# A change to a kernel

A Trainium2 kernel in raw Bass. Each change is traced through the code before it is run; then its result is given, and at the end why.

## The inputs

From the reference program:

~~~python
D_MODEL = 1024
BATCH = 1
SEQ = 256
DEPTH = 2
CHUNK = 64
D_HEAD = 64
QBLOCK = 128
ROPE_THETA = 10000.0
EPS = 1e-6
A_HEADS = 4
A_DV = 2 * D_HEAD
B_HEADS = 8
B_LOOKBACK = 8
B_BAND = (B_LOOKBACK + 1) * CHUNK
B_MAX_REL = 256
B_REL_SIZE = CHUNK + B_MAX_REL
C_HEADS = 4
C_DV = 2 * D_HEAD
N_BRANCH = 3
D_FF = 2816
A_QK = A_HEADS * 2 * D_HEAD
A_V = A_HEADS * A_DV
B_QKV = B_HEADS * D_HEAD
C_QK = C_HEADS * D_HEAD
C_V = C_HEADS * C_DV
SPLITS = (A_QK, A_QK, A_V, B_QKV, B_QKV, B_QKV, C_QK, C_QK, C_V, C_V, N_BRANCH * D_MODEL)
IN_COLS = sum(SPLITS)
DEPTH_2 = 1
GRID_W = 64
CTX_LEN = 256
D_MIX = D_MODEL
F_WIDTH = D_MIX // 4
N_FGROUPS = 4
FGROUP_DIM = F_WIDTH // N_FGROUPS
SSD_WIDTH = D_MIX - F_WIDTH
SSD_HEAD_DIM = 64
SSD_HEADS = SSD_WIDTH // SSD_HEAD_DIM
SSD_GROUPS = 4
HEADS_PER_GROUP = SSD_HEADS // SSD_GROUPS
D_STATE = 128
BC_WIDTH = SSD_GROUPS * D_STATE
CONV_DIM = SSD_WIDTH + 2 * BC_WIDTH
D_CONV = 7
CHUNK_2 = 128
XBC_OFF = F_WIDTH + SSD_WIDTH
def setup_inputs(seed=0):
    out = dict(first_inputs(seed))
    for name, value in second_inputs(seed + 1).items():
        if name != "x":
            out[name + "_2"] = value
    return out
def setup_inputs(seed=0):
    import zlib
    import numpy as np
    out = dict(_drawn_inputs(seed))
    spreads = {}
    factors = {'ffn1_norm': 3.332,
     'a_q_norm': 4.504,
     'a_k_norm': 4.52,
     'a_lambda_q1': 4.159,
     'a_subln': 4.328,
     'b_q_norm': 8.0,
     'b_k_norm': 8.0,
     'c_out_norm': 16.975,
     'ffn2_norm': 4.953,
     'b_ada_2': 13.679,
     'g_post_mix_2': 23.712,
     'g_post_ffn_2': 23.832,
     'conv_b_2': 46.529,
     'd_skip_2': 46.222,
     'g_ssd_2': 23.336,
     'a_lambda_q2': 3.685,
     'b_rel_bias': 3.731,
     'ctx_2': 8.0,
     'c_ctx_2': 7.156,
     'g_pre_mix_2': 7.481,
     'g_pre_ffn_2': 6.224,
     'a_log_2': 3.793}
    for name, (base, spread) in spreads.items():
        noise = np.random.default_rng([zlib.crc32(name.encode()), seed]).standard_normal(out[name].shape)
        drawn = base * np.exp(spread * noise) if base else spread * noise
        out[name] = __import__('jax').numpy.asarray(drawn.astype(out[name].dtype))
    for name, factor in factors.items():
        out[name] = (out[name] * factor).astype(out[name].dtype)
    return out
~~~

## The kernel

This version passes the check below. Parts that the changes do not touch are left out, as marked.

~~~python
import math
from contextlib import ExitStack
import numpy as np
import concourse.bass as bass
from concourse import mybir
F32 = mybir.dt.float32
F32R = mybir.dt.float32r
ALU = mybir.AluOpType
ACT = mybir.ActivationFunctionType
AX = mybir.AxisListType
P = 128
D = 1024
KT = D // P
S = 256
# ... lines 15 to 17 left out
FC = DFF // P
FI = FC // 2
# ... lines 20 to 23 left out
FFN_SLABS = 3 * FI
# ... lines 25 to 44 left out
def ada_of(f, i):
    return ADA_FFN * f + i - 2 if f < N_ADA // ADA_FFN and 2 <= i < 2 + ADA_FFN else None
ORDER = (("dt", 0), ("conv", 0), ("uz", 0), ("uz", 1), ("conv", 1), ("conv", 2), ("conv", 3), ("conv", 4), ("conv", 5),
# ... lines 48 to 50 left out
N_CTX = 6
# ... lines 52 to 54 left out
def weight_stream():
    after = {}
    for f in range(len(FFN_AT)):
        for i in range(1, FI):
            if ada_of(f, i) is not None:
                after[FFN_AT[f] + 3 * i - 1] = (True, ada_of(f, i))
            if ctx_of(f, i) is not None:
# ... lines 62 to 75 left out
def down_at(i):
    return 3 * i + 4 if i < FI - 1 else FFN_SLABS - 1
# ... lines 78 to 109 left out
RB = 258
def build_program(nc, t):
# ... lines 112 to 133 left out
    ones = sb("ones", [P, P])
# ... lines 135 to 137 left out
    sel = sb("sel", [P, 32])
# ... lines 139 to 266 left out
    ps = ctx.enter_context(nc.psum_tensor("ps", [P, 8, 512], F32))
# ... lines 268 to 286 left out
    gate_scaled, gate_evac, sig_ready, hid_ready, hid_hi_ready, hid_lo_ready = (
        sem(n) for n in ("gate_scaled", "gate_evac", "sig_ready", "hid_ready", "hid_hi_ready", "hid_lo_ready"))
# ... lines 289 to 303 left out
    dve_step = sem("dve_step")
# ... lines 305 to 307 left out
    mods_evac, mods_summed, rows_evac = sem("mods_evac"), sem("mods_summed"), sem("rows_evac")
# ... lines 309 to 313 left out
    cdt_done, csums_done, h0_ready = (
        sem(n) for n in ("cdt_done", "csums_done", "h0_ready"))
# ... lines 316 to 386 left out
    def _(pool):
# ... lines 388 to 427 left out
        for j in range(N_CTX):
# ... lines 429 to 431 left out
            for h in range(2):
                c = 2 * j + h
                if 1 <= c <= 10:
                    cols = slice(h * S, (h + 1) * S)
                    dst = cxs_t[:, c - 1, :] if c <= XC else cb_t[:, c - 1 - XC, :]
                    ins = pool.tensor_tensor(dst, cpost[:, j % 2, cols], ccex[:, j % 2, cols], ALU.mult)
# ... lines 438 to 479 left out
    def _(act):
# ... lines 481 to 501 left out
        def ada_evacuate(a, bank):
            ada_used(act, a)
            at_least(act, mods_summed, a)
            act.activation(ada_rows[:, :], ps[:, bank, 0:256], ACT.Copy).then_inc(rows_evac, 1)
# ... lines 506 to 515 left out
        def ffn(g0, f):
            def gate_sigmoid(i):
                act.wait_ge(gate_scaled, f * FI + i + 1)
                sigmoid(t_exp[:, :]).then_inc(sig_ready, 1)
            def hidden_hi(i):
                act.wait_ge(hid_ready, f * FI + i + 1)
# ... lines 522 to 526 left out
            def ctx_conv(i):
                bank = 6 - 2 * (i % 2)
                if ctx_of(f, i + 1) is not None:
                    cut_hi(CTX0 + ctx_of(f, i + 1))
                j = ctx_of(f, i)
                if j is not None:
                    cols = slice(0, S if j == N_CTX - 1 else 2 * S)
                    slab_used(act, CTX0 + j)
                    at_least(act, cconv_low, j - 1)
                    if j == 2:
                        act.wait_ge(cdt_done, 1)
                    act.activation(cpre[:, j % 2, cols], ps[:, bank, cols], ACT.Copy).then_inc(cpre_evac, 1)
# ... lines 539 to 548 left out
                if i == 8:
                    act.wait_ge(csums_done, 1)
                    act.activation(tail_c, ps[:, bank, 0:48], ACT.Exp).then_inc(tail_ready, 1)
            def ctx_tokens(i):
                bank = 6 - 2 * (i % 2)
# ... lines 554 to 557 left out
                for h in range(2):
                    c = 2 * j + h
                    if 1 <= c <= 10:
                        q = c - 1 if c <= XC else c - 1 - XC
                        dst = (cxs_tok if c <= XC else cb_tok)[:, :, q * P:(q + 1) * P]
                        ins = act.activation(dst, ps[:, bank, h * S:(h + 1) * S].rearrange("p (t n) -> p t n", n=P), ACT.Copy)
# ... lines 564 to 574 left out
            for i in range(1, FI):
                if ada_of(f, i) is not None:
                    ada_evacuate(ada_of(f, i), 6 - 2 * (i % 2))
# ... lines 578 to 589 left out
                if i < FI - 1:
# ... lines 591 to 593 left out
        act.dma_start(ones[:, :], t["ones"]).then_inc(ones_landed, 16)
# ... lines 595 to 811 left out
            if c in (9, 11, 13, 16, 18):
                tokens((9, 11, 13, 16, 18).index(c))
            if c in (10, 11, 12, 14, 15, 16):
                seg_exps((10, 11, 12, 14, 15, 16).index(c))
            if kind == "dt":
                wait_chunk(act, c)
                act.activation(dtT[0:24, :], ps[0:24, c % 4, 0:S], ACT.Copy).then_inc(dtT_ready, 1)
            elif kind == "conv":
                conv_base(j)
                if j >= 1:
                    conv_sigmoid(j - 1)
                if j == 1:
                    softplus_exp(1)
                if j == 2:
                    softplus_ln(1)
            else:
                wait_chunk(act, c)
                dst = u_t[:, j, :] if j < 2 else z_t[:, j - 2, :]
                act.activation(dst, ps[:, c % 4, 0:S], ACT.Copy).then_inc(uz_evac, 1)
            if c % 2 == 1 and 1 <= c // 2:
                cut_hi(b2 + c // 2 + 4)
            if c == 19:
                conv_sigmoid(NCONV - 1)
                z_sigmoid(0)
        cut_hi(b2 + WOUT20 + 3)
        z_sigmoid(1)
        z_sigmoid(2)
        slab_used(act, b2 + WOUT20 - 1)
        act.activation(hhi[:, 0:2, :], u_t[:, :, :], ACT.Copy).then_inc(ycat_hi_ready, 1)
        for j in range(XC // 2):
            act.wait_ge(y_gated, j + 1)
            act.activation(sq[:, 2 * j:2 * j + 2, :], z_t[:, 2 * j:2 * j + 2, :], ACT.Square).then_inc(sq2_ready, 1)
        rsqrt2(1)
        for j in range(1, 4):
            act.wait_ge(y_normed, j)
            act.activation(hhi[:, 2 * j:2 * j + 2, :], z_t[:, 2 * j - 2:2 * j, :], ACT.Copy).then_inc(ycat_hi_ready, 1)
        cut_hi(b2 + WOUT20 + 4)
        cut_hi(b2 + WOUT20 + 5)
        for j in range(4):
            slab_used(act, b2 + WOUT20 + j)
            act.activation(sq[:, 2 * j:2 * j + 2, :], ps[:, 4 + j, :], ACT.Square).then_inc(sq2_ready, 1)
        rsqrt2(2)
        cut_hi(b2 + FFN30 + 2)
        for j in range(4):
            act.wait_ge(x_mixed, 1 + j)
            act.activation(sq[:, 2 * j:2 * j + 2, :], xT[:, 2 * j:2 * j + 2, :], ACT.Square).then_inc(sq2_ready, 1)
        rsqrt2(3)
        for j in range(4):
            act.wait_ge(gx_ready, j + 1)
            act.activation(hhi[:, 2 * j:2 * j + 2, :], gx[:, j % 2, :], ACT.Copy).then_inc(h_hi_ready, 1)
        cut_hi(b2 + FFN30 + 3)
        ffn(b2 + FFN30, 2 * DEPTH)
        for j in range(4):
            if j < 3:
                act.wait_ge(acc_done, 3 * 2 * DEPTH + j + 1)
            else:
                slab_used(act, b2 + FFN30 + FFN_SLABS - 1)
            act.activation(sq[:, 2 * j:2 * j + 2, :], ps[:, j, :], ACT.Square).then_inc(sq2_ready, 1)
        rsqrt2(4)
    @block.tensor
    def _(pe):
        def weights(g):
            slot = PLACE[g] % NS
            pe.wait_ge(lo_done[slot], SPLITS[g])
            return slot
        def ada(a, bank):
            slot = ADA_PLACE[a] % NS
            pe.wait_ge(landed[slot], 16 * (ADA_PLACE[a] // NS + 1))
            if a == 0:
                pe.wait_ge(c_ready, 1)
            for j in range(2):
                for kk in range(4):
                    k = 4 * j + kk
                    ins = pe.matmul(ps[32 * kk:32 * kk + 32, bank, 0:256], c_pad[:, k, :], raw[:, slot, k * 256:(k + 1) * 256],
                                    start=(j == 0), stop=(j == 1), tile_position=(0, 32 * kk))
            ins.then_inc(used[slot], 1)
        def ada_sum(a, bank):
            pe.wait_ge(rows_evac, a + 1)
            cols = ada_rows[:, :].rearrange("p (m s n) -> p m s n", m=2, s=4)
            for q in range(4):
# ... lines 892 to 897 stand in the diff
            w_hi, w_lo = (w[:, slot, b * P:(b + 1) * P] for w in (whi, wlo))
            pe.matmul(out, w_hi, hi, start=start, stop=False, skip_group_check=skip)
            pe.matmul(out, w_lo, hi, start=False, stop=False, skip_group_check=skip)
            return pe.matmul(out, w_hi, lo, start=False, stop=stop, skip_group_check=skip)
        def token_sums(n, token_major):
            bank = 6 if token_major else 7
            if n == 0:
                pe.wait_ge(ones_landed, 16)
            pe.wait_ge(sq_added, n + 1)
            for k in range(2):
                ins = pe.matmul(ps[:, bank, 0:S], ones[:, :], sq[:, k, :], start=(k == 0), stop=(k == 1))
            if token_major:
                for tt in range(ST):
                    for k in range(2):
                        ins = pe.matmul(ps[:, bank, S + tt:S + tt + 1], sq[:, k, tt * P:(tt + 1) * P],
                                        ones[:, 0:1], start=(k == 0), stop=(k == 1))
            ins.then_inc(ssum_done, 1)
        def ffn(g0, f, n, h_hi, h_lo):
            def chunk(g, bank):
                slot = weights(g)
                for c in range(2):
                    for k in range(KT):
                        ins = block3(ps[:, bank, c * S:(c + 1) * S], slot, c * KT + k, h_hi[:, k, :],
                                     h_lo[:, k, :], start=(k == 0), stop=(k == KT - 1))
                ins.then_inc(used[slot], 1)
            def down(i):
                slot = weights(g0 + down_at(i))
                pe.wait_ge(hid_lo_ready, f * FI + i + 1)
                hi, lo = hid_hi[i % 2], hid_lo[i % 2]
                for k in range(2):
                    for m in range(KT):
                        ins = block3(ps[:, m // 2, (m % 2) * S:(m % 2 + 1) * S], slot, k * KT + m,
                                     hi[:, k, :], lo[:, k, :],
                                     start=(i == 0 and k == 0 and m % 2 == 0), stop=False, skip=True)
                ins.then_inc(used[slot], 1)
            def ctx_first(i):
                bank = 6 - 2 * (i % 2)
                j = ctx_of(f, i)
                if j is not None:
                    if j == 0:
                        pe.wait_ge(hc_lo_ready, 4)
                    slot = weights(CTX0 + j)
                    for c in range(1 if j == N_CTX - 1 else 2):
                        for k in range(KT):
                            ins = block3(ps[:, bank, c * S:(c + 1) * S], slot, c * KT + k, hhi[:, k, :], hlo[:, k, :],
                                         start=(k == 0), stop=(k == KT - 1))
                    ins.then_inc(used[slot], 1)
                if i == 8:
                    pe.wait_ge(dA_ready, 1)
                    pe.wait_ge(tables_landed, 16 * 3)
                    f_, b_ = slice(0, 12), slice(12, 24)
                    sums = (((GT, dAc[0][:, f_]), (ones[:, :], dAc[1][:, f_])), ((LT, dAc[0][:, b_]),),
                            ((GT, dAc[1][:, f_]),), ((LT, dAc[1][:, b_]), (ones[:, :], dAc[0][:, b_])))
                    for q, terms in enumerate(sums):
                        for t_, (lhs, rhs) in enumerate(terms):
                            ins = pe.matmul(ps[:, bank, 12 * q:12 * q + 12], lhs, rhs, start=(t_ == 0), stop=(t_ == len(terms) - 1))
                    ins.then_inc(csums_done, 1)
            def ctx_second(i):
                bank = 6 - 2 * (i % 2)
                if i == 3:
                    pe.wait_ge(cpre_evac, 2)
                    for tt in range(ST):
# ... lines 960 to 965 stand in the diff
                    if i == 8:
                        pe.wait_ge(tail_ready, 1)
                    pe.wait_ge(cconv_silu, j + 1)
                    for h in range(2):
                        c = 2 * j + h
                        if 1 <= c <= 10:
                            src = cxs_t[:, c - 1, :] if c <= XC else cb_t[:, c - 1 - XC, :]
                            for tt in range(ST):
                                ins = pe.transpose(ps[:, bank, h * S + tt * P:h * S + (tt + 1) * P],
                                                   src[:, tt * P:(tt + 1) * P], ident[:, :])
                    ins.then_inc(ctok_done, 1)
            def ctx_evacuated(i):
                if ctx_of(f, i) is not None:
                    pe.wait_ge(cpre_evac, i - 1)
                if i == 3:
                    pe.wait_ge(dt_abs, 1)
                if 5 <= i < 5 + N_CTX:
                    pe.wait_ge(ctok_ready, i - 4)
            at_least(pe, gate_evac, f * FI)
            at_least(pe, hid_ready, f * FI)
            for j in range(4):
                pe.wait_ge(h_lo_ready, 4 * n + j + 1)
                for half in range(2):
                    slot = weights(g0 + half) if j == 0 else PLACE[g0 + half] % NS
                    for c in range(2):
                        for k in (2 * j, 2 * j + 1):
                            ins = block3(ps[:, 4 + half, c * S:(c + 1) * S], slot, c * KT + k, h_hi[:, k, :], h_lo[:, k, :],
                                         start=(c == 0 and k == 0), stop=(k == KT - 1), skip=True)
                    if j == 3:
                        ins.then_inc(used[slot], 1)
            if f == 2:
                pe.wait_ge(csq_ready, 1)
                for k in range(2):
                    ins = pe.matmul(ps[:, 7, S:2 * S], ones[:, :], csq[:, k, :], start=(k == 0), stop=(k == 1))
# ... lines 1000 to 1017 stand in the diff
                if i >= 2:
                    pe.wait_ge(hid_ready, f * FI + i - 1)
                elif n < NF3:
                    pe.wait_ge(var_ready, n + 1)
# ... lines 1022 to 1029 stand in the diff
            slot = weights(g0 + down_at(FI - 1))
            pe.wait_ge(hid_lo_ready, f * FI + FI)
            hi, lo = hid_hi[(FI - 1) % 2], hid_lo[(FI - 1) % 2]
            for m in range(KT):
                for k in range(2):
                    ins = block3(ps[:, m // 2, (m % 2) * S:(m % 2 + 1) * S], slot, k * KT + m,
                                 hi[:, k, :], lo[:, k, :], start=False, stop=(k == 1), skip=True)
                if m % 2 == 1 and m < KT - 1:
                    ins.then_inc(acc_done, 1)
            ins.then_inc(used[slot], 1)
        for l in range(DEPTH):
            m = l * LAYER_SLABS
            n = 3 * l
            ffn(m, 2 * l, n, h1hi, h1lo)
            def group(g):
                if g >= 2:
                    pe.wait_ge(proj_evac, NGRP * l + g - 1)
                for half in range(2):
                    slot = weights(m + PROJ0 + 2 * g + half)
                    for kk in range(4):
                        k = 4 * half + kk
                        if g == 0 and kk % 2 == 0:
                            pe.wait_ge(h_lo_ready, 4 * (n + 1) + k // 2 + 1)
                        w_hi, w_lo = (w[:, slot, kk * 512:(kk + 1) * 512] for w in (whi, wlo))
                        for tt in range(ST):
                            out = ps[:, 2 * (g % 2) + tt, :]
                            h_hi, h_lo = (h[:, k, tt * P:(tt + 1) * P] for h in (h1hi, h1lo))
                            pe.matmul(out, h_hi, w_hi, start=(k == 0), stop=False)
                            pe.matmul(out, h_hi, w_lo, start=False, stop=False)
                            ins = pe.matmul(out, h_lo, w_hi, start=False, stop=(k == KT - 1))
                    ins.then_inc(used[slot], 1)
                if g == 0:
                    token_sums(n + 1, True)
            def stage(k):
                at_least(pe, att_free, l * NATT + k)
            def transposes(k, tiles):
                for j, tile in enumerate(tiles):
                    ins = pe.transpose(ps_flat[:, 2048 + j * P:2048 + (j + 1) * P], tile, ident[:, :])
                ins.then_inc(att_full, 1)
            def scores(k, width):
                tt = 1 if width == S else 0
                for j in range(4):
                    for par in range(2):
                        rows = slice(64 * par, 64 * par + 64)
                        c = 2048 + (4 * par + j) * width
# ... lines 1075 to 1087 stand in the diff
                                     h1lo[:, kk, :], start=(kk == 0), stop=(kk == KT - 1))
                ins.then_inc(used[slot], 1)
            def q_and_k(qk, heads_per_tile_cols):
                return [qk[:, tt, part, c * P:(c + 1) * P] for part in range(2)
                        for c in range(heads_per_tile_cols) for tt in range(ST)]
            def values(h):
                cols = slice(h * P, (h + 1) * P)
                pe.matmul(ps[:, 5, cols], pT[:, 3 * h, :], vA[:, 0, cols], start=True, stop=False)
                pe.matmul(ps[:, 5, cols], pT[:, 3 * h + 1, :], vA[:, 1, cols], start=False, stop=True)
                return pe.matmul(ps[:, 4, cols], pT[:, 3 * h + 2, :], vA[:, 0, cols], start=True, stop=True)
            def b_head(p):
                h = 2 * (p % 4) + p // 4
                return slice(h * HD, (h + 1) * HD)
            for g in range(5):
                group(g)
            if l == 0:
                pe.wait_ge(const_landed, 64)
            stage(TA)
            pe.wait_ge(qk_ready, 3 * l + 1)
            transposes(TA, q_and_k(qkA, 4))
            group(5)
            stage(SA1)
            scores(SA1, S)
            group(6)
            stage(SA0)
            scores(SA0, P)
            group(7)
            stage(TB)
            pe.wait_ge(qk_ready, 3 * l + 2)
            transposes(TB, q_and_k(qkB, 4))
            group(8)
            stage(WA)
            pe.wait_ge(w_ready, l + 1)
            transposes(WA, [src for h in range(AH)
                            for src in (score1[:, h, 0:P], score1[:, h, P:S], score0[:, h, :])])
            gate_slab(0)
            stage(PVA)
            for h in range(AH):
                ins = values(h)
            ins.then_inc(att_full, 1)
            stage(SB1)
            scores(SB1, S)
            gate_slab(1)
            stage(SB0)
            scores(SB0, P)
            gate_slab(2)
# ... lines 1134 to 1140 stand in the diff
            transposes(WB1, [score1[:, p, kt * P:(kt + 1) * P] for p in range(8) for kt in range(2)])
            gate_slab(5)
            stage(PVB1)
            for p in range(8):
                for kt in range(2):
                    ins = pe.matmul(ps[:, 4, b_head(p)], pT[:, 2 * p + kt, :], vB[:, kt, b_head(p)],
                                    start=(kt == 0), stop=(kt == 1))
            ins.then_inc(att_full, 1)
            stage(WB0)
            pe.wait_ge(exps_ready, 4 * l + 4)
            transposes(WB0, [score0[:, p, :] for p in range(8)])
            gate_slab(6)
            stage(PVB0)
            for p in range(8):
                ins = pe.matmul(ps[:, 4, b_head(p)], pT[:, p, :], vB[:, 0, b_head(p)], start=True, stop=True)
            ins.then_inc(att_full, 1)
            gate_slab(7)
            stage(SC)
            for j in range(2):
                for par in range(2):
                    rows = slice(64 * par, 64 * par + 64)
                    for kt in range(2):
                        width = S - kt * P
                        ins = pe.matmul(ps[:, 4 + 2 * par + kt, j * width:(j + 1) * width],
                                        qkT[rows, 2 + j, kt * P:(kt + 1) * P],
                                        qkT[rows, j, kt * P:S], start=True, stop=True)
            ins.then_inc(att_full, 1)
            gate_slab(8)
            stage(PVC)
            for h in range(CH):
                cols = slice(h * P, (h + 1) * P)
                pe.matmul(ps[:, 4, cols], pTC[:, h, 0, 0:P], vC[:, 0, cols], start=True, stop=True)
                for kt in range(2):
                    ins = pe.matmul(ps[:, 5, cols], pTC[:, h, kt, P:S], vC[:, kt, cols],
                                    start=(kt == 0), stop=(kt == 1))
            ins.then_inc(att_full, 1)
            gate_slab(9)
# ... lines 1178 to 1184 stand in the diff
            for q in range(6):
                if q == 3:
                    pe.wait_ge(y_ready, 3 * l + 3)
                    transposes(TYC, [y_c[:, tt, c * P:(c + 1) * P] for c in range(4) for tt in range(ST)])
                if q == 4:
                    stage(NATT)
# ... lines 1191 to 1196 stand in the diff
                        kk = 4 * (q // 2) + k
                        ins = block3(ps_flat[:, c:c + S], slot, mm * 4 + k, yT_hi[:, kk, :], yT_lo[:, kk, :],
                                     start=(k == 0), stop=(k == 3))
                ins.then_inc(used[slot], 1)
            def wout(q, half):
                slot = weights(m + WOUT0 + q) if half == 0 else PLACE[m + WOUT0 + q] % NS
                pe.wait_ge(m_lo_ready, 2 * l + half + 1)
                for c in range(2):
                    for k in range(4 * half, 4 * half + 4):
                        ins = block3(ps[:, q, c * S:(c + 1) * S], slot, c * KT + k, m_hi[:, k, :],
                                     m_lo[:, k, :], start=(c == 0 and k == 0), stop=(k == KT - 1), skip=True)
                if half == 1:
                    ins.then_inc(used[slot], 1)
            wout(0, 0)
            wout(1, 0)
            wout(0, 1)
            wout(1, 1)
            wout(2, 0)
            wout(2, 1)
            wout(3, 0)
            wout(3, 1)
            ffn(m + FFN20, 2 * l + 1, n + 2, h1hi, h1lo)
        def sums2(k, count, bank, src, waits):
            for j in range(count):
                if j % 2 == 0:
                    pe.wait_ge(sq2_ready, waits[j // 2])
                ins = pe.matmul(ps[:, bank, 0:S], ones[:, :], src[:, j, :], start=(j == 0), stop=(j == count - 1))
            ins.then_inc(sum2_done, 1)
        b2 = BLOCK2_0
        pe.wait_ge(x_ready, 4 * NF3 - 3)
        sums2(0, KT, 0, sq[:, :, :], [1, 2, 3, 4])
        def state(d, g, bank, pairs):
            for j, (lhs, rhs) in enumerate(pairs):
                ins = pe.matmul(ps[:, bank + 2 * d + g // 2, (g % 2) * S:(g % 2) * S + 192], lhs[:, g * P:(g + 1) * P],
                                rhs[:, g * 192:(g + 1) * 192], start=(j == 0), stop=(j == len(pairs) - 1))
            return ins
        pe.wait_ge(hid_ready, 2 * DEPTH * FI)
        pe.wait_ge(ctok_ready, N_CTX)
        pe.wait_ge(xw_ready, 1)
        for d in range(2):
            for g in range(NG):
                ins = state(d, g, 4, [(cb_tok[:, i, :], xw_c[i][:, d, :]) for i in range(2)])
        ins.then_inc(states_done, 1)
        def projected(c, ins):
            if c % 2 == 0 and c < 22:
                ins.then_inc(proj2_done, 1)
            else:
                ins.then_inc(used[PLACE[b2 + c // 2] % NS], 1)
        for j in range(4):
            pe.wait_ge(hx_lo_ready, j + 1)
            if j == 0:
                pe.wait_ge(var2_ready, 1)
                pe.wait_ge(x_ready, 4 * NF3)
            for c in range(4):
                slot = weights(b2 + c // 2) if j == 0 else PLACE[b2 + c // 2] % NS
                for k in (2 * j, 2 * j + 1):
                    ins = block3(ps[:, c, 0:S], slot, (c % 2) * KT + k, hhi[:, k, :], hlo[:, k, :],
                                 start=(k == 0), stop=(k == KT - 1))
                if j == 3:
                    projected(c, ins)
        def projection(c):
            slot = weights(b2 + c // 2)
            before, j = ORDER[c - 4]
            pe.wait_ge({"dt": dtT_ready, "conv": conv_ready, "uz": uz_evac}[before], j + 1)
            for k in range(KT):
                ins = block3(ps[:, c % 4, 0:S], slot, (c % 2) * KT + k, hhi[:, k, :], hlo[:, k, :],
                             start=(k == 0), stop=(k == KT - 1))
            projected(c, ins)
        def segments(v):
            n = v % 3
            at_least(pe, seg_exp, v)
            pe.wait_ge(rows_ready, v // 3 + 1)
            for d, between in enumerate((GT, LT)):
                pe.matmul(ps[:, 4 + d, :].rearrange("p (h n) -> p h n", n=P), between, dA_rows[d][:, 4 * n:4 * n + 4, :],
                          start=True, stop=False)
            for d in range(2):
                out = ps[:, 4 + d, :].rearrange("p (h n) -> p h n", n=P)
                ins = pe.matmul(out, ident_r[:, :], mask_r[:, d, :].unsqueeze(1).to_broadcast([P, 4, P]), start=False, stop=True)
            ins.then_inc(seg_done, 1)
        def tokens(q):
# ... lines 1277 to 1286 left out
        for c in range(4, 23):
# ... lines 1288 to 1293 left out
            if c == 8:
                pe.wait_ge(dA_ready, 2)
                f_, b_ = slice(0, 12), slice(12, 24)
                sums = ((GT, dAx[0][:, f_]), (LT, dAx[1][:, b_]), (ones[:, :], dAx[0][:, f_]), (ones[:, :], dAx[1][:, b_]),
# ... lines 1298 to 1397 left out
    def _(dve):
# ... lines 1399 to 1413 left out
        def token_scale(n, width):
            bank = 6 if width == RB else 7
            dve.wait_ge(ssum_done, n + 1)
            dve.tensor_scalar(var[:, 0:width], ps[:, bank, 0:width], 1.0 / D, EPS, ALU.mult, ALU.add)\
# ... lines 1418 to 1421 left out
        def mods_out(a, bank):
            dve.wait_ge(mods_summed, a + 1)
            done(dve.transpose(ada_turned[:, :], ps[:, bank, 256:320]))
            dve.tensor_copy(mods_raw[:, 2 * a:2 * a + 2, :],
                            ada_turned[:, :].rearrange("p (m n) -> p m n", m=2)[:, :, 0:2]).then_inc(mods_evac, 1)
# ... lines 1427 to 1449 left out
            return update
        b_ada = vec2("b_ada").unsqueeze(2).to_broadcast([P, 6 * KT, 2])
        conv_w = vec2("conv_w").rearrange("p (c k) -> p c k", k=TAPS)
        conv_b = vec2("conv_b")
        mid = TAPS // 2
        def modulation(first, last):
            m = slice(first, last)
            dve.wait_ge(ctx_landed, 32)
            dve.wait_ge(mods_evac, last // 2)
            done(tt_(mods[:, m, :], mods_raw[:, m, :], b_ada[:, m, :], ALU.add))
        def dt_value(v, src):
            t24 = "p (t n) -> p t n"
            done(tt_(dv[v].rearrange(t24, n=24), src.rearrange(t24, n=24), vec2("dt_bias").unsqueeze(1).to_broadcast([P, 2, 24]),
                     ALU.add))
            dve.scalar_tensor_tensor(dabs[v], dv[v], -1.0, dv[v], ALU.mult, ALU.max).then_inc(dt_abs, 1)
        def dt_plus(v):
            dve.wait_ge(dt_exp, v + 1)
            dve.tensor_scalar(dabs[v], du[v], 1.0, None, ALU.add).then_inc(dt_u, 1)
        def dt_final(v):
            dve.wait_ge(dt_ln, v + 1)
            done(dve.tensor_scalar(dabs[v], dabs[v], -1.0, None, ALU.add))
            done(dve.tensor_scalar(dt_[v], dabs[v], 0.0, None, ALU.is_equal))
            tt_(dabs[v], dabs[v], dt_[v], ALU.add)
            done(tt_(dln[v], dln[v], dt_[v], ALU.add))
            done(dve.reciprocal(dabs[v], dabs[v]))
            done(tt_(dln[v], dln[v], du[v], ALU.mult))
            done(tt_(dln[v], dln[v], dabs[v], ALU.mult))
            done(dve.scalar_tensor_tensor(dt_[v], dv[v], 0.0, dln[v], ALU.max, ALU.add))
            dve.wait_ge(a_exp, 1)
            t24 = "p (t n) -> p t n"
            dve.scalar_tensor_tensor(dA[v].rearrange(t24, n=24), dt_[v].rearrange(t24, n=24), -1.0,
                                     aexp.unsqueeze(1).to_broadcast([P, 2, 24]), ALU.mult, ALU.mult).then_inc(dA_ready, 1)
        def ctx_conv(j, h):
            c = 2 * j + h
            if 1 <= c <= 10:
                q = c - 1
                cols = slice(h * S, (h + 1) * S)
                dve.wait_ge(cpre_evac, j + 1)
                at_least(dve, cconv_silu, j - 1)
                src, dst = cpre[:, j % 2, cols], cpost[:, j % 2, cols]
                done(dve.tensor_scalar(dst, src, conv_w[:, q, mid:mid + 1], conv_b[:, q:q + 1], ALU.mult, ALU.add))
                for d in (-3, -2, -1, 1, 2, 3):
                    lo, hi = max(0, -d), S - max(0, d)
                    done(dve.scalar_tensor_tensor(dst[:, lo:hi], src[:, lo + d:hi + d], conv_w[:, q, mid + d:mid + d + 1],
                                                  dst[:, lo:hi], ALU.mult, ALU.add))
                ins = dve.tensor_scalar(ccex[:, j % 2, cols], dst, LOWEST, None, ALU.max)
                if h == 1 or c == 10:
                    ins.then_inc(cconv_low, 1)
        def ffn(g0, f):
            r2b = rscale[:, 0:S].unsqueeze(1).to_broadcast([P, 2, S])
            pair = "p (a b) -> p a b"
            def gate(i):
                bank = 4 + 2 * (i % 2)
                slab_used(dve, g0 + 3 * i - 1 if i else g0)
                tt_(t_gate[:, :].rearrange(pair, a=2), ps[:, bank, :].rearrange(pair, a=2), r2b, ALU.mult)\
                    .then_inc(gate_evac, 1)
                dve.wait_ge(gate_evac, f * FI + i + 1)
                dve.tensor_scalar(t_exp[:, :], t_gate[:, :], LOWEST, None, ALU.max).then_inc(gate_scaled, 1)
                done(tt_(t_up[:, :].rearrange(pair, a=2), t_gate[:, :].rearrange(pair, a=2), r2b, ALU.mult))
            def up(i):
                bank = 5 + 2 * (i % 2)
                dve.wait_ge(sig_ready, f * FI + i + 1)
                done(tt_(t_up[:, :], t_up[:, :], t_exp[:, :], ALU.mult))
                slab_used(dve, g0 + 3 * i if i else g0 + 1)
                tt_(t_hid[:, :], ps[:, bank, :], t_up[:, :], ALU.mult).then_inc(hid_ready, 1)
            def hidden_lo(i):
                dve.wait_ge(hid_hi_ready, f * FI + i + 1)
                tt_(hid_lo[i % 2][:, :, :].rearrange("p a b -> p (a b)"), t_hid[:, :],
                    hid_hi[i % 2][:, :, :].rearrange("p a b -> p (a b)").bitcast(F32),
                    ALU.subtract).then_inc(hid_lo_ready, 1)
            gate(0)
            up(0)
            cut_lo(g0 + 4)
            hidden_lo(0)
            for i in range(1, FI):
                gate(i)
                cut_lo(g0 + 3 * i + 2)
                if f == 3 and 0 <= i - 3 < N_CTX:
                    ctx_conv(i - 3, 0)
                up(i)
# ... lines 1530 to 1537 stand in the diff
                else:
                    hidden_lo(i)
                    cut_lo(g0 + 3 * i + 3)
                if f == 3 and 0 <= i - 3 < N_CTX:
                    ctx_conv(i - 3, 1)
                cut_lo(g0 + 3 * i + 4)
                if f == 2 and i == 2:
                    modulation(0, 2 * KT)
                    done(dve.tensor_scalar(amix[:, :, :], mods[:, KT:2 * KT, :], 1.0, None, ALU.add))
                    done(tt_(amix[:, :, :], amix[:, :, :], vec2("g_pre_mix").unsqueeze(2).to_broadcast([P, KT, 2]), ALU.mult))
                    dve.wait_ge(crsq_ready, 1)
                    newton(cvar[:, :], crsq[:, :], cstep[:, :], crs[:, :]).then_inc(crs_ready, 1)
                if f == 2 and i == 4:
                    dve.wait_ge(cnorm_ready, 1)
                    for k in range(KT):
                        ins = dve.tensor_scalar(ctxT[:, k, :], ctxT[:, k, :], amix[:, k, 1:2], mods[:, k, 1:2], ALU.mult, ALU.add)
                    ins.then_inc(cmod_ready, 1)
                if f == 3 and i == 4:
                    dt_plus(0)
                if f == 3 and i == 5:
                    dt_final(0)
                if f == 3 and i == 8:
                    dve.wait_ge(tail_ready, 1)
                    tt_(wc, tail_c, dt_[0], ALU.mult).then_inc(wx_ready, 1)
                if f == 3 and i == 9:
                    dve.wait_ge(tables_landed, 16 * 3)
                    dve.tensor_copy(ident_r[:, :], ident[:, :])
                    dve.tensor_scalar(mask_r[:, :, :], tri[:, 2:4, :], -2.0 ** 100, None, ALU.mult).then_inc(masks_ready, 1)
                    modulation(2 * KT, 6 * KT)
                    done(dve.tensor_scalar(affn, mods[:, 4 * KT:5 * KT, 0], 1.0, None, ALU.add))
                    tt_(affn, affn, vec2("g_pre_ffn"), ALU.mult)
                    tt_(gmix, mods[:, 2 * KT:3 * KT, 0], vec2("g_post_mix"), ALU.mult)
                    done(tt_(gffn, mods[:, 5 * KT:6 * KT, 0], vec2("g_post_ffn"), ALU.mult))
        dve.wait_ge(cvec_landed, 16)
        dve.tensor_scalar(csilu[:, :], cvec[:, :], LOWEST, None, ALU.max).then_inc(c_low, 1)
        for j in range(4):
            low(0, j)
        cut_lo(0)
        cut_lo(1)
        for l in range(DEPTH):
            m = l * LAYER_SLABS
            n = 3 * l
            if l > 0:
                split(n, add_ffn(m - FFN_SLABS, 2 * l - 1))
            cut_lo(m + 2)
            cut_lo(m + 3)
            token_scale(n, S)
            if l == 1:
                dve.wait_ge(csum_done, 1)
                dve.tensor_scalar(cvar[:, :], ps[:, 7, S:2 * S], 1.0 / D, EPS, ALU.mult, ALU.add).then_inc(cvar_ready, 1)
            if l == 0:
                dve.wait_ge(c_sig, 1)
                done(dve.memset(c_pad[:, :, :], 0.0))
                tt_(c_pad[:, :, 0:2], csilu[:, :].rearrange("p (k v) -> p k v", v=2),
                    cvec[:, :].rearrange("p (k v) -> p k v", v=2), ALU.mult)
                dve.wait_ge(const_landed, 64)
                done(tt_(sel[:, :], ident[:, 0:32], ident[:, 32:64], ALU.add))
                done(tt_(sel[:, :], sel[:, :], ident[:, 64:96], ALU.add))
                tt_(sel[:, :], sel[:, :], ident[:, 96:128], ALU.add).then_inc(c_ready, 1)
            ffn(m, 2 * l)
            split(n + 1, add_ffn(m, 2 * l))
            m += PROJ0
            cut_lo(m + 2)
            cut_lo(m + 3)
            token_scale(n + 1, RB)
            def vec(name):
                a, b = PV[name]
                return pv[:, a:b]
            dve.wait_ge(const_landed, 64)
            dve.wait_ge(pv_landed, 16 * (l + 1))
            lv = vec("lambdas").rearrange("p (a b d) -> p a b d", a=2, b=2)
            lam_v = small[:, 224:226]
            prod = tmp[:, 0, 0:128].rearrange("p (a d) -> p a d", a=2)
            done(tt_(prod, lv[:, :, 0, :], lv[:, :, 1, :], ALU.mult))
            dve.tensor_reduce(lam_v, prod, AX.X, ALU.add).then_inc(lam_ready, 1)
            lam_init, one_minus = vec("lam")[:, 0:1], vec("lam")[:, 1:2]
            dve.tensor_scalar(vec("subln"), vec("subln"), one_minus, None, ALU.mult)
            for part in range(2):
                d = slice(part * HD, (part + 1) * HD)
                tt_(cosg[:, :, part, :], rope_cos[:, :, :], vec("a_qk")[:, d].unsqueeze(1).to_broadcast([P, ST, HD]), ALU.mult)
# ... lines 1618 to 1671 left out
            def score_max(k, stage, score, keys, bias):
                dve.wait_ge(att_full, l * NATT + stage + 1)
                src = ps_flat[:, 2048:2048 + 8 * keys].rearrange("p (m n) -> p m n", m=8)
                if bias is None:
# ... lines 1676 to 1841 left out
        update = add_ffn(DEPTH * LAYER_SLABS - FFN_SLABS, 2 * DEPTH - 1)
        for j in range(4):
            update(j)
        def norm2_start(k, bank, channels):
            dve.wait_ge(sum2_done, k + 1)
            dve.tensor_scalar(var2[:, :], ps[:, bank, 0:S], 1.0 / channels, EPS, ALU.mult, ALU.add).then_inc(var2_ready, 1)
# ... lines 1848 to 1850 left out
        def norm2(k, bank, channels):
            norm2_start(k, bank, channels)
# ... lines 1853 to 2005 left out
def ffn_stream(gate, up, down):
# ... lines 2007 to 2009 left out
    for i in range(1, FI):
        out += [g[i], u[i], d[i - 1]]
    out.append(d[FI - 1])
# ... lines 2013 to 2043 left out
def lay_out(a):
# ... lines 2045 to 2095 left out
    out["ones"] = np.ones((P, P), f)
# ... lines 2097 to 2110 left out
~~~

## The check

Each version is built for the chip and then run in the instruction-level simulator with its race detector on. The run must end, and the outputs must be finite and agree with the reference within bounds. A version can fail by a data race, a semaphore race, a deadlock, NaN or inf, wrong values, a read of memory that it has not written, or a refusal by the build. The simulator fills memory that was never written with NaN and refuses most reads of bytes that still belong to an earlier tile.

## Change 1, to the kernel above

~~~diff
--- before.py
+++ after.py
@@ -892,6 +892,11 @@
                 ins = pe.matmul(ps[32 * q:32 * q + 32, bank, 256:320].rearrange("p (m n) -> p m n", m=2), sel[:, :],
                                 cols[:, :, q, :], start=True, stop=True, tile_position=(0, 32 * q))
             ins.then_inc(mods_summed, 1)
+        def settle(bank):
+            cols = ones[:, :].rearrange("p (m s n) -> p m s n", m=2, s=2)
+            for q in range(4):
+                pe.matmul(ps[32 * q:32 * q + 32, bank, 256:320].rearrange("p (m n) -> p m n", m=2), sel[:, :],
+                          cols[:, :, q % 2, :], start=True, stop=True, tile_position=(0, 32 * q))
         LE, GE, GT, LT = (tri[:, j, :] for j in range(4))
         dAc, dAx = ([dA[v][:, 24 * i:24 * i + 24] for i in range(2)] for v in range(2))
         def block3(out, slot, b, hi, lo, start, stop, skip=False):
@@ -960,6 +965,7 @@
                         ins = pe.transpose(ps[:, bank, 24 * tt:24 * tt + 24], cpre[0:24, 0, tt * P:(tt + 1) * P],
                                            ident[0:24, 0:24])
                     ins.then_inc(cdt_done, 1)
+                    settle(bank)
                 j = i - 5
                 if 0 <= j < N_CTX:
                     pe.wait_ge(cpre_evac, min(i - 1, N_CTX))
@@ -1000,18 +1006,25 @@
                 ins.then_inc(csum_done, 1)
             if n < NF3:
                 token_sums(n, False)
+            if f > 0:
+                settle(6)
             for i in range(1, FI):
                 if i >= 2:
                     pe.wait_ge(gate_evac, f * FI + i - 1)
                     if ada_of(f, i - 1) is not None:
-                        pe.wait_ge(mods_evac, ada_of(f, i - 1) + 1)
+                        pe.wait_ge(rows_evac, ada_of(f, i - 1) + 1)
+                    if ada_of(f, i - 2) is not None:
+                        pe.wait_ge(mods_evac, ada_of(f, i - 2) + 1)
                     if f == 3:
                         ctx_evacuated(i - 1)
                 chunk(g0 + 3 * i - 1, 4 + 2 * (i % 2))
-                a = ada_of(f, i)
+                a, before = ada_of(f, i), ada_of(f, i - 1)
+                if a is not None or before is not None:
+                    pe.wait_ge(gate_evac, f * FI + i)
                 if a is not None:
-                    pe.wait_ge(gate_evac, f * FI + i)
                     ada(a, 6 - 2 * (i % 2))
+                if before is not None:
+                    ada_sum(before, 6 - 2 * (i % 2))
                 if f == 3:
                     pe.wait_ge(gate_evac, f * FI + i)
                     ctx_first(i)
@@ -1022,8 +1035,6 @@
                     if f == 2:
                         pe.wait_ge(cvar_ready, 1)
                 chunk(g0 + 3 * i, 5 + 2 * (i % 2))
-                if a is not None:
-                    ada_sum(a, 6 - 2 * (i % 2))
                 if f == 3:
                     ctx_second(i)
                 down(i - 1)
@@ -1075,13 +1086,15 @@
                         ins = pe.matmul(ps_flat[:, c:c + width], qkT[rows, j, tt * P:(tt + 1) * P],
                                         qkT[rows, 4 + j, 0:width], start=True, stop=True)
                 ins.then_inc(att_full, 1)
-            def gate_slab(k):
+            def gate_slab(k, settled=False):
                 bank = (k + 2) % 4
                 if k < 4:
                     pe.wait_ge(proj_evac, NGRP * l + (8 if k < 2 else 9))
                 else:
                     pe.wait_ge(gsig_scaled, NGATE * l + k - 3)
                 slot = weights(m + GATE0 + k)
+                if settled:
+                    settle(bank)
                 for c in range(2):
                     for kk in range(KT):
                         ins = block3(ps[:, bank, c * S:(c + 1) * S], slot, c * KT + kk, h1hi[:, kk, :],
@@ -1134,7 +1147,7 @@
             stage(TC)
             pe.wait_ge(qk_ready, 3 * l + 3)
             transposes(TC, q_and_k(qkC, 2))
-            gate_slab(3)
+            gate_slab(3, True)
             gate_slab(4)
             stage(WB1)
             pe.wait_ge(exps_ready, 4 * l + 3)
@@ -1178,7 +1191,7 @@
             stage(TYAB)
             pe.wait_ge(y_ready, 3 * l + 2)
             transposes(TYAB, [y[:, tt, c * P:(c + 1) * P] for y in (y_a, y_b) for c in range(4) for tt in range(ST)])
-            gate_slab(10)
+            gate_slab(10, True)
             gate_slab(11)
             stage(TYC)
             pe.wait_ge(gsig_scaled, NGATE * l + NGATE)
@@ -1191,6 +1204,8 @@
                 if q >= 2:
                     pe.wait_ge(br_evac, 6 * l + q - 1)
                 slot = weights(m + BR0 + q)
+                if q == 3:
+                    settle(2)
                 for mm in range(4):
                     c = (q % 2) * 1024 + mm * S
                     for k in range(4):
@@ -1530,8 +1545,8 @@
                 if f == 3 and i == 3:
                     dve.wait_ge(cdt_done, 1)
                     dt_value(0, ps[:, 4, 0:48])
-                if ada_of(f, i) is not None:
-                    mods_out(ada_of(f, i), 6 - 2 * (i % 2))
+                if ada_of(f, i - 1) is not None:
+                    mods_out(ada_of(f, i - 1), 6 - 2 * (i % 2))
                 if i < FI - 1:
                     cut_lo(g0 + 3 * i + 3)
                     hidden_lo(i)
~~~

### Trace

1. Inventory of the hunks, in order.
 - `settle(bank)`: new helper. It issues four matmuls of `sel` by `ones` into `ps[32q:32q+32, bank, 256:320]`, with no wait and no increment.
 - `ctx_second`, i == 3: `settle(bank)` after the `cdt_done` increment. bank = 6 - 2*(3 % 2) = 4.
 - `ffn` on PE: `settle(6)` when f > 0, before the loop.
 - Loop head: waits become `rows_evac` for `ada_of(f, i-1)` and `mods_evac` for `ada_of(f, i-2)`.
 - `ada_sum` moves one trip later, behind the next `ada`, in bank 6 - 2*(i % 2).
 - `gate_slab` gains `settled`, used for k = 3 and k = 10; branch q == 3 gains `settle(2)`.
 - DVE: `mods_out` runs for `ada_of(f, i-1)` in trip i's bank.

2. Are the operands of `settle` legal and written? `ones` is [128, 128]; split m=2, s=2, n=32, the slice at q % 2 gives [128, 2, 32], which is 64 columns and matches 256:320. `sel` is [128, 32], giving 32 output partitions, with the tile position (0, 32q) that `ada_sum` also uses. PE waits `ones_landed` in `token_sums(0, False)`. `sel` is finished before `c_ready`, which PE waits at `if a == 0` inside f = 0. Every `settle` comes after f = 0. Both operands are ready.

3. Does the moved `ada_sum` keep its counts? `ada_of` is non-empty from i = 2 on; the constant ADA_FFN is not printed. With `modulation(2 * KT, 6 * KT)` asking `mods_evac` 24, a value of 8 (f = 0..2, i = 2..9) fits the loop to i = 10. Trips in f = 0:
 - i = 2: bank 6. `ada(0)`, then no sum. ACT: `at_least(act, mods_summed, 0)`, reads bank 6 columns 0:256, `rows_evac` = 1.
 - i = 3: PE waits `rows_evac` 1 before the gate chunk in bank 6. `ada(1)` goes to bank 4 columns 0:256. `ada_sum(0)` goes to bank 4 columns 256:320 and raises `mods_summed` to 1.
 - i = 4: PE waits `rows_evac` 2 and `mods_evac` 1 before the chunk in bank 4.
 - i = 10: `ada_sum(7)` in bank 6, with `mods_out(7, 6)` on DVE in the same trip.
 There is no cycle. ACT's wait for `mods_summed` 1 is met by a sum issued in the same PE trip, and that sum needs `rows_evac` 1 and `gate_evac` 3, both raised in trip 2. DVE reaches `mods_out(0)` after `up(3)`, whose chunk follows the sum without needing `mods_evac` 1. The bank is reused only after both evacuations.

4. What do ACT and DVE do in bank 4 at i = 3? ACT waits its `ada` slot and `mods_summed` >= 1, then reads `ps[:, 4, 0:256]`. DVE waits `mods_summed` >= 1, then transposes `ps[:, 4, 256:320]`. The same increment releases both, and neither waits for the other. Earlier, the read for `mods_out(a)` came after `rows_evac` a+1, so ACT had finished.
 DVE also runs `up(3)` first, which delays it but gives no order against ACT. The Trainium skill's PSUM page states that two different engines on one bank and quadrant at once collide, reads against reads and disjoint columns included. So this is an unordered same-bank pair. Both are reads, so whether the check counts it is less certain than for a write.

5. `settle(4)` at i = 3 of f = 3. The lines in order:
 - PE: `pe.wait_ge(cpre_evac, 2)`, so ACT's copies for j = 0 and j = 1 are done and bank 4 is free.
 - PE: transposes into `ps[:, 4, 24*tt:24*tt+24]`, then `ins.then_inc(cdt_done, 1)`.
 - PE: four matmuls into `ps[32q.., 4, 256:320]`, after the increment.
 - DVE: `dve.wait_ge(cdt_done, 1)`, then `dt_value(0, ps[:, 4, 0:48])`, which reads bank 4 on all partitions.
 Is anything between the four writes and DVE's read? The increment is attached to the last transpose, so it covers nothing behind it. `settle` raises no semaphore, and DVE's wait for `cdt_done` does not cover it. In the other direction, PE waits `dt_abs` only in `ctx_evacuated(3)`, at the head of trip 4, behind `settle`. DVE's earlier work in the trip ends with `up(3)`, released by the chunk that precedes `ctx_second` on PE, so DVE can already be standing at the `cdt_done` wait. Then PE writes bank 4 while DVE reads bank 4. Columns 0:48 and 256:320 differ, but a bank is a single RAM per partition, and the PSUM page's rule is to guard by bank and quadrant, not by address. All four quadrants are hit. No line closes this.

6. Do the values survive `settle(4)`? Its `start=True` clears bits, not data, so columns 0:48 keep their content. The next chunk in bank 4 starts afresh at i = 4. Without the collision nothing would be wrong in value.

7. `settle(6)` before the loop. For f = 1, `stage(NATT)` at q == 4 has drained attention from banks 4 to 7. For f = 2 the `h_lo_ready` waits come from DVE work issued after `mods_out(15, 6)`, and `hid_ready` f*FI covers the gates. For f = 3, `stage(NATT)` of layer 1 again precedes it. `token_sums(n, False)` sits in bank 7. The chunk at i = 1 then starts both halves of bank 6 and overwrites 256:320. For f = 4 the norm's banks are left out; the printed lines show no open reader of bank 6.

8. `gate_slab(3, True)`: bank (3+2) % 4 = 1, after `proj_evac` 9. `gate_slab(10, True)`: bank 0, after `gsig_scaled` NGATE*l + 7. In both, the block of the slab itself writes that bank next under the same wait and starts each half. `settle(2)` at q == 3: columns begin at 1024, banks 2 and 3, after `br_evac` 6*l + 2, which covers q = 1, the last user. These close on those waits.

9. Weighing. The counts and values hold, and no deadlock shows. Two same-bank pairs lack an order: ACT's and DVE's reads during the `ada` trips (met first, but read against read), and PE's writes against DVE's read after `cdt_done`, where a write is involved and the writes directly follow the increment that releases the reader. The second is the firmer fault. The forecast is a data race as a PSUM bank conflict; the residual chance of passing is that the detector compares bytes rather than banks.

Verdict before the run: it fails with a data race (chance of passing: 14 in 100).

### Result

The version failed with a data race.

~~~text
PsumBankConflict: PSUM bank conflict (core 0): DVE READ(ps) and the earlier PE WRITE(ps) both use PSUM bank 4, partitions 0-31, and nothing orders them: the earlier instruction is PE instruction #9029 and engine DVE is only synchronized with PE instructions through #9028.
Prior Instruction I-12566 :  PE Matmult out=[dt.float32@ps_set+2304:[[4096, 32], [1, 64]]] in=[dt.float32@ones_57_set:[[128, 128], [64, 2], [1, 32]], dt.float32@sel_61_set:[[32, 128], [1, 32]]] start_tensor_calc=True stop_tensor_calc=True tile_size=(128, 32) tile_position=(0, 0) 
Current Instruction I-18421 : DVE TensorTensor wait:S[cdt_done]>=1 out=[dt.float32@small2_153_set+24:[[1000, 128], [1, 48]]] in=[dt.float32@ps_set+2048:[[4096, 128], [1, 48]], dt.float32@pc_114_set+204:[[252, 128], [0, 2], [1, 24]]] op=AluOpType.add  update:S[dve_step]++1
~~~

## Trying a fix

Step 5 found this. PE WRITE I-12566 (#9029) is the first matmul of `settle(bank)` in bank 4, partitions 0-31; DVE I-18421 is `dt_value(0, ps[:, 4, 0:48])`, synchronized only through #9028, which carries `cdt_done`. The settling matmuls must precede that increment and follow `cpre_evac` 2.

~~~diff
--- before.py
+++ after.py
@@ -962,9 +962,9 @@
                 if i == 3:
                     pe.wait_ge(cpre_evac, 2)
+                    settle(bank)
                     for tt in range(ST):
                         ins = pe.transpose(ps[:, bank, 24 * tt:24 * tt + 24], cpre[0:24, 0, tt * P:(tt + 1) * P],
                                            ident[0:24, 0:24])
                     ins.then_inc(cdt_done, 1)
-                    settle(bank)
                 j = i - 5
                 if 0 <= j < N_CTX:
~~~

The four writes now lie between ACT's last read of bank 4 and the transposes, so `cdt_done` on the last transpose covers them. No count changes, and columns 256:320 and 0:48 are disjoint. The ada reads look ordered if the left-out `gate_sigmoid` follows `ada_evacuate` on ACT, because `up(i)` waits `sig_ready`. The remaining risk is `settle(6)` at f = 4, whose surrounding norm banks are left out. Chance of passing: 89 in 100.

The patched version passed the check.

The run confirms that `settle(bank)` ahead of the transposes closes the race and that nothing behind it fails, `settle(6)` at f = 4 included; the patched version was not run on a chip. It cures the fault, giving up only the settling matmuls' place behind `cdt_done`. "must precede that increment" is too strong: behind `pe.wait_ge(dt_abs, 1)` they would also be ordered. The guess about `gate_sigmoid` rests on left-out lines.

## Why change 1 failed

An increment on a matmul or transpose vouches for that instruction and those before it, since by the Trainium skill's TensorE page they complete in program order; it says nothing of PE writes issued later. The skill's PSUM page sets the guard by bank and quadrant, so disjoint columns do not help. Before the change, PE wrote nothing more to bank 4 between the transpose that raises `cdt_done` and its wait for `dt_abs`.

The fault could show on a chip if the two accesses overlap in time (not run): the PSUM page has a TensorE write against a VectorE read raising `PSUM_COLLISION`, with colliding reads mostly returning wrong data.

The trace in hindsight. The forecast before the first run was right, and step 5 decided it.

Step 4 is false in "delays it but gives no order against ACT": `up(3)` holds `dve.wait_ge(sig_ready, f * FI + i + 1)`, and ACT makes that increment in `gate_sigmoid`. The printed ACT loop begins with `ada_evacuate`; if the sigmoid of the same trip follows it, as is likely, ACT's read is finished first. Its place is in left-out lines, so "an unordered same-bank pair" was not shown. Step 9's "Two same-bank pairs lack an order" repeats the claim; only the second pair was shown. The patched version keeps the first pair and passed.

The 8 in step 3 was inferred from `mods_evac` 24 over three `ffn` calls. Step 7 rested on left-out lines for f = 4; the patched version's pass leaves no objection by the check.

To carry over. When matmuls are added to a PSUM bank after the instruction that signals its reader, check that each added write to that bank and quadrant is either covered by the signal on which the reader waits or issued behind a wait for the reader to finish, as `dt_abs` gives here, even where the columns are disjoint. Before calling two readers unordered, follow every wait the later one passes, such as `sig_ready` in `up`.
